# Two-layer conditioned transformer with three attention or retention branches

A Trainium2 kernel in Tile, and a series of changes to it. Each change is traced through the code, then its result is given.

The host packs every weight block into a stream of 128 by 1024 units. load_to() brings the units in by DMA on SP into "raw" or "p4" slots, and split_to() turns each weight except the modulation weights into a high and a low float32r part in "p4" tiles, so that mm3() can use three matmuls per product. go() runs a list of items, each a group of matmuls into PSUM banks of tags "pj", "S", "T" and "O" usually followed by an evacuation, with delayed side steps in between. The first item, start_item(), runs begin() under its own manual_schedule and interleaves the modulation matmuls, the norm and the first six projections. Tile derives the semaphores from the accesses and gives each tile a slot of its tag at its first write, in code order within the tag; build() also fixes the order of SP.

## The inputs

The reference program's inputs, by name, type and shape:

~~~text
x: float32 [1, 256, 1024]
c: float32 [1, 1024]
ctx: float32 [1, 256, 1024]
c_ctx: float32 [1024]
w_ada: float32 [2, 1024, 6144]
b_ada: float32 [2, 6144]
norm1_g: float32 [2, 1024]
norm2_g: float32 [2, 1024]
w_in: float32 [2, 1024, 12288]
qn_g: float32 [2, 128]
kn_g: float32 [2, 128]
sink: float32 [2, 8]
ret_logit: float32 [2, 2, 4]
ret_norm_g: float32 [2, 2048]
w_pa: float32 [2, 1024, 1024]
w_pb: float32 [2, 1024, 1024]
w_pc: float32 [2, 2048, 1024]
w_o: float32 [2, 1024, 1024]
w_ff1: float32 [2, 1024, 4096]
w_ff2: float32 [2, 4096, 1024]
final_g: float32 [1024]
~~~

## The kernel

This version passes the check below. Parts that the changes do not touch are left out, as marked.

~~~python
import numpy as np
import concourse.bass as bass
import concourse.tile as tile
from concourse import mybir
F32 = mybir.dt.float32
F32R = mybir.dt.float32r
I32 = mybir.dt.int32
AF = mybir.ActivationFunctionType
ALU = mybir.AluOpType
AX = mybir.AxisListType
P = 128
D = 1024
KT = D // P
LAT = 256
CTX = 256
TOK = LAT + CTX
DEPTH = 2
GRID_W = 64
EPS = 1e-6
NEG = -1e30
HD = 128
C_HEADS = 4
FF = 4 * D
A_Q, A_K, A_V = 0, 1024, 1280
B_Q, B_K, B_V = 1536, 2560, 2816
C_Q, C_K, C_V, C_G = 3072, 4096, 5120, 7168
G_A, G_B, G_C = 9216, 10240, 11264
N_UNITS = DEPTH * 200 + 16 + 32 + 48
RAW_BUFS = 4
AHEAD = 3
WARM = 26
S_BADA = 0
S_N1 = S_BADA + DEPTH * 48
S_N2 = S_N1 + DEPTH * 8
S_FG = S_N2 + DEPTH * 8
S_QN = S_FG + 8
S_KN = S_QN + DEPTH
S_C = S_KN + DEPTH
S_RN = S_C + 16
S_SINK = S_RN + DEPTH * 16
S_LOGIT = S_SINK + DEPTH * 8
S_N = S_LOGIT + DEPTH * 8
T_ID = 0
T_SEL = 128
T_COSA = T_SEL + 2
T_SINA, T_COSC, T_SINC = T_COSA + 256, T_COSA + 512, T_COSA + 768
T_D = T_COSA + 1024
T_N = T_D + 384
class Pair:
    def __init__(self, h, l):
        self.h, self.l = h, l
    def cols(self, a, b):
        return Pair(self.h[:, a:b], self.l[:, a:b])
class Unit:
    def __init__(self, kind, mat, layer, ks, col):
        self.desc = (kind, mat, layer, tuple(ks), col)
        self.raw = self.pair = None
        self.tag = "raw"
class Item:
    def __init__(self, units, run, split=True, need=None):
        self.units, self.run, self.split, self.need = units, run, split, need
class Builder:
    def __init__(self, tc, stream, xT, small, tabs, out, pools):
        self.tc, self.nc = tc, tc.nc
        self.T, self.S, self.V = tc.nc.tensor, tc.nc.scalar, tc.nc.vector
        self.stream, self.xT, self.small_d, self.tabs_d, self.out = stream, xT, small, tabs, out
        self.pool, self.stp, self.ps, self.const = pools
        self.units = []
        self.items = []
        self.side = []
        self.now = 0
        self.forced = 0
        self.limit = 2
    def s2(self, dt=F32, shape=(128, 512), name="s2"):
        return self.pool.tile(list(shape), dt, tag="s2", name=name)
    def p4(self, shape=(128, 2, 512), name="p4"):
        return self.pool.tile(list(shape), F32R, tag="p4", name=name)
    def st(self, n, name="st"):
        return self.stp.tile([128, 8], F32, tag="st", name=name)[:, 0:n]
    def bank(self, tag, name=None):
        return self.ps.tile([128, 512], F32, tag=tag, name=name or tag)
    def pair(self, n):
        if n == TOK:
            t = self.p4(name="pair")
        else:
            t = self.s2(F32R, (128, 2, 256), name="pairs")
        return Pair(t[:, 0, 0:n], t[:, 1, 0:n])
    def split(self, pair, src):
        self.S.activation(out=pair.h, in_=src, func=AF.Copy)
        self.V.tensor_tensor(out=pair.l, in0=src, in1=pair.h.bitcast(F32), op=ALU.subtract)
    def mm3(self, out, w, x, first, last):
        mm = self.T.matmul
        mm(out, lhsT=w.h, rhs=x.h, start=first, stop=False)
        mm(out, lhsT=w.h, rhs=x.l, start=False, stop=False)
        mm(out, lhsT=w.l, rhs=x.h, start=False, stop=last)
    def rsqrt(self, src, n, mult):
        V = self.V
        ms, y, a = self.st(n), self.st(n), self.st(n)
        V.tensor_scalar(out=ms, in0=src, scalar1=mult, scalar2=EPS, op0=ALU.mult, op1=ALU.add)
        V.tensor_scalar(out=y.bitcast(I32), in0=ms.bitcast(I32), scalar1=1, scalar2=None, op0=ALU.logical_shift_right)
        V.tensor_scalar(out=y.bitcast(I32), in0=y.bitcast(I32), scalar1=-1, scalar2=0x5F3759DF, op0=ALU.mult, op1=ALU.add)
        for _ in range(3):
            V.tensor_tensor(out=a, in0=y, in1=y, op=ALU.mult)
            V.scalar_tensor_tensor(out=a, in0=a, scalar=-0.5, in1=ms, op0=ALU.mult, op1=ALU.mult)
            V.scalar_tensor_tensor(out=y, in0=a, scalar=1.5, in1=y, op0=ALU.add, op1=ALU.mult)
        return y
    def col_stats(self, sq, n, bank="S"):
        ps = self.bank(bank, "stat")
        for t in range(n // 128):
            self.T.matmul(ps[:, t:t + 1], lhsT=sq[:, t * 128:(t + 1) * 128], rhs=self.ones[:, 0:1], start=True, stop=True)
        return ps[:, 0:n // 128]
    def spread(self, r, n, bank="S"):
        dg = self.s2(name="diag")
        R = self.bank(bank, "R")
        for t in range(n // 128):
            c = slice(t * 128, (t + 1) * 128)
            self.V.tensor_scalar(out=dg[:, c], in0=self.ident, scalar1=r[:, t:t + 1], scalar2=None, op0=ALU.mult)
            self.T.matmul(R[:, c], lhsT=self.ones, rhs=dg[:, c], start=True, stop=True)
        return R
    def load_to(self, n):
        n = min(n, len(self.units))
        while self.loaded < n:
            u = self.units[self.loaded]
            u.raw = self.pool.tile([128, 1024], F32, tag=u.tag, name="raw")
            self.nc.sync.dma_start(out=u.raw, in_=self.stream[self.loaded])
            self.loaded += 1
    def split_to(self, n):
        n = min(n, len(self.units))
        while self.done < n:
            u = self.units[self.done]
            self.load_to(self.done + 1)
            if u.split:
                H, L = self.p4((128, 1024), "wh"), self.p4((128, 1024), "wl")
                u.pair = Pair(H, L)
                self.split(u.pair, u.raw)
            self.done += 1
            self.load_to(self.done + RAW_BUFS)
    def push(self, fn, delay=None, cond=None):
        self.side.append((self.now + (self.delay if delay is None else delay), cond, fn))
    def side_step(self, force=False):
        for i, (t, cond, fn) in enumerate(self.side):
            if (force or t <= self.now) and (cond is None or cond()):
                del self.side[i]
                fn()
                return True
        return False
class Layers(Builder):
    def setup(self):
        nc, V, S, T = self.nc, self.V, self.S, self.T
        c = self.const
        self.small = c.tile([128, S_N], F32, name="small")
        self.tabs = c.tile([128, T_N], F32, name="tabs")
        nc.sync.dma_start(out=self.small[:, 0:S_RN], in_=self.small_d[:, 0:S_RN])
        self.X = []
        self.load_x()
        nc.scalar.dma_start(out=self.tabs[:, 0:T_COSA], in_=self.tabs_d[:, 0:T_COSA])
        self.ident = self.tabs[:, T_ID:T_ID + 128]
        self.sel = self.tabs[:, T_SEL:T_SEL + 2]
        self.dist = self.tabs[:, T_D:T_D + 384]
        self.cosA, self.sinA = self.tabs[:, T_COSA:T_COSA + 256], self.tabs[:, T_SINA:T_SINA + 256]
        self.cosC, self.sinC = self.tabs[:, T_COSC:T_COSC + 256], self.tabs[:, T_SINC:T_SINC + 256]
        self.ones = c.tile([128, 128], F32, name="ones")
        V.memset(self.ones, 1.0)
        warm = self.bank("T", "warm")
        for _ in range(WARM):
            T.matmul(warm[:, 0:128], lhsT=self.ones, rhs=self.ones, start=True, stop=True)
        self.sT = c.tile([128, 8, 32], F32, name="sT")
        V.memset(self.sT, 0.0)
        cc = self.small[:, S_C:S_C + 16]
        th = c.tile([128, 16], F32, name="th")
        S.activation(out=th, in_=cc, func=AF.Tanh, scale=0.5)
        V.scalar_tensor_tensor(out=th, in0=th, scalar=1.0, in1=cc, op0=ALU.add, op1=ALU.mult)
        V.tensor_scalar(out=self.sT[:, :, 0:2], in0=th.rearrange("p (k r) -> p k r", r=2), scalar1=0.5, scalar2=None, op0=ALU.mult)
        self.mods = [c.tile([128, 6, 8, 2], F32, name=f"mods{l}") for l in range(DEPTH)]
        self.G = [c.tile([128, 2, 8, 2], F32, name=f"G{l}") for l in range(DEPTH)]
        self.g1h = [c.tile([128, 8, 2], F32, name=f"g1h{l}") for l in range(DEPTH)]
    def load_tables(self):
        self.nc.sync.dma_start(out=self.tabs[:, T_COSA:T_N], in_=self.tabs_d[:, T_COSA:T_N])
        self.nc.sync.dma_start(out=self.small[:, S_RN:S_N], in_=self.small_d[:, S_RN:S_N])
    def setup_late(self):
        V, S, c = self.V, self.S, self.const
        self.mask = c.tile([128, 384], F32, name="mask")
        m2 = self.s2()[:, 0:384]
        V.tensor_scalar(out=m2, in0=self.dist, scalar1=128.0, scalar2=NEG, op0=ALU.is_gt, op1=ALU.mult)
        V.tensor_scalar(out=self.mask, in0=self.dist, scalar1=-128.0, scalar2=NEG, op0=ALU.is_lt, op1=ALU.mult)
        V.tensor_tensor(out=self.mask, in0=self.mask, in1=m2, op=ALU.add)
        self.gnh = c.tile([128, DEPTH * 16], F32, name="gnh")
        V.tensor_scalar(out=self.gnh, in0=self.small[:, S_RN:S_RN + DEPTH * 16], scalar1=0.5, scalar2=None, op0=ALU.mult)
        self.nsink = c.tile([128, DEPTH * 8], F32, name="nsink")
        V.tensor_scalar(out=self.nsink, in0=self.small[:, S_SINK:S_SINK + DEPTH * 8], scalar1=-1.0, scalar2=None, op0=ALU.mult)
        n = DEPTH * 8
        x = self.small[:, S_LOGIT:S_LOGIT + n]
        t = [c.tile([128, n], F32, name=f"ls{i}") for i in range(4)]
        self.lg = c.tile([128, n], F32, name="lg")
        self.nlg = c.tile([128, n], F32, name="nlg")
        self.lg256 = c.tile([128, n], F32, name="lg256")
        V.scalar_tensor_tensor(out=t[0], in0=x, scalar=-1.0, in1=x, op0=ALU.mult, op1=ALU.min)
        S.activation(out=t[0], in_=t[0], func=AF.Exp)
        V.tensor_scalar(out=t[1], in0=t[0], scalar1=2.0, scalar2=None, op0=ALU.add)
        V.reciprocal(out=t[1], in_=t[1])
        V.tensor_tensor(out=t[1], in0=t[1], in1=t[0], op=ALU.mult)
        V.tensor_tensor(out=t[2], in0=t[1], in1=t[1], op=ALU.mult)
        V.tensor_scalar(out=t[3], in0=t[2], scalar1=1.0 / 19, scalar2=None, op0=ALU.mult)
        for d in (17, 15, 13, 11, 9, 7, 5, 3):
            V.scalar_tensor_tensor(out=t[3], in0=t[3], scalar=1.0 / d, in1=t[2], op0=ALU.add, op1=ALU.mult)
        V.scalar_tensor_tensor(out=t[3], in0=t[3], scalar=1.0, in1=t[1], op0=ALU.add, op1=ALU.mult)
        V.tensor_scalar(out=t[0], in0=x, scalar1=0.0, scalar2=None, op0=ALU.min)
        V.scalar_tensor_tensor(out=self.lg, in0=t[3], scalar=-2.0, in1=t[0], op0=ALU.mult, op1=ALU.add)
        V.tensor_scalar(out=self.nlg, in0=self.lg, scalar1=-1.0, scalar2=None, op0=ALU.mult)
        V.tensor_scalar(out=self.lg256, in0=self.lg, scalar1=256.0, scalar2=None, op0=ALU.mult)
    def load_x(self):
        self.X = [self.s2(name=f"x{k}") for k in range(KT)]
        for k in range(KT):
            self.nc.sync.dma_start(out=self.X[k], in_=self.xT[k])
    def bada(self, l, md):
        return self.small[:, S_BADA + l * 48 + md * 8:S_BADA + l * 48 + md * 8 + 8]
    def ada_fine(self, l, k, units):
        T, V = self.T, self.V
        ps = self.bank("S", "adaf")
        for j, u in enumerate(units):
            for i in range(4):
                T.matmul(ps[32 * i:32 * i + 32, 0:256], lhsT=self.sT[:, 4 * j + i, :], rhs=u.raw[:, i * 256:(i + 1) * 256],
                         start=(j == 0), stop=(j == 1), tile_position=(0, 32 * i))
        cp = self.s2(name="adac")
        V.tensor_copy(out=cp[:, 0:256], in_=ps[:, 0:256])
        return ps, cp
    def ada_fine_end(self, l, k, ps, cp):
        T, V = self.T, self.V
        for c in range(2):
            T.matmul(ps[:, 256 + 2 * c:258 + 2 * c], lhsT=cp[:, c * 128:(c + 1) * 128], rhs=self.sel, start=True, stop=True)
        for md in range(2):
            V.tensor_scalar(out=self.mods[l][:, md, k, :], in0=ps[:, 256 + 2 * md:258 + 2 * md], scalar1=self.bada(l, md)[:, k:k + 1],
                            scalar2=None, op0=ALU.add)
        self.ada_gain(l, 0, k)
    def ada_gain(self, l, which, k):
        o = (S_N1, S_N2)[which] + l * 8 + k
        self.V.tensor_scalar(out=self.G[l][:, which, k, :], in0=self.mods[l][:, 1 + 3 * which, k, :], scalar1=1.0,
                             scalar2=self.small[:, o:o + 1], op0=ALU.add, op1=ALU.mult)
    def ada_items(self, l, md, bank):
        hold = {}
        def step(k, u):
            def run():
                T, V = self.T, self.V
                if k == 0:
                    hold["ps"] = self.bank(bank, "ada")
                ps = hold["ps"]
                for i in range(4):
                    T.matmul(ps[32 * i:32 * i + 32, 0:256], lhsT=self.sT[:, k, :], rhs=u.raw[:, i * 256:(i + 1) * 256],
                             start=(k == 0), stop=(k == 7), tile_position=(0, 32 * i))
                self.prefetch()
                if k == 7:
                    cp = self.s2(name="adac")
                    V.tensor_copy(out=cp[:, 0:256], in_=ps[:, 0:256])
                    self.push(lambda: end(cp, ps))
            return run
        def end(cp, ps):
            T, V = self.T, self.V
            for c in range(2):
                T.transpose(ps[:, 256 + c * 128:256 + (c + 1) * 128], cp[:, c * 128:(c + 1) * 128], self.ident)
            for c in range(2):
                src = ps[:, 256 + c * 128:256 + (c + 1) * 128].rearrange("p (i q) -> p i q", q=32)
# ... lines 262 to 270 left out
            self.ada_done.add((l, md))
        return [Item([u], step(k, u), split=False) for k in range(8) for u in [Unit("AR", "w_ada", l, [k], md * 1024)]]
    def prefetch(self):
        self.split_to(self.at + AHEAD)
    def acc_begin(self):
        self.acc, self.nr, self.nR = {}, {}, {}
    def acc_add(self, k, a, b):
        x, n = self.X[k][:, a:b], b - a
        if a not in self.acc:
            self.acc[a] = self.s2(name="acc")[:, 0:n]
            self.S.activation(out=self.acc[a], in_=x, func=AF.Square)
        else:
            sq = self.s2(name="sq")[:, 0:n]
            self.S.activation(out=sq, in_=x, func=AF.Square)
            self.V.tensor_tensor(out=self.acc[a], in0=self.acc[a], in1=sq, op=ALU.add)
    def norm_stat(self, a, b):
        n = b - a
        self.nr[a] = self.rsqrt(self.col_stats(self.acc[a], n), n // 128, 1.0 / D)
    def norm_spread(self, a, b):
        if a not in self.nr:
            self.norm_stat(a, b)
        if a not in self.nR:
            self.nR[a] = self.spread(self.nr[a], b - a)
        return self.nR[a]
    def make_h(self, l, which, k, a, b, n):
        V, S, R = self.V, self.S, self.nR[a]
        t = self.s2(name="ht")
        V.tensor_tensor(out=t[:, a:b], in0=self.X[k][:, a:b], in1=R[:, 0:b - a], op=ALU.mult)
        G, sh = self.G[l][:, which, k], self.mods[l][:, 3 * which, k]
        if a < LAT:
            e = min(b, LAT)
            S.activation(out=t[:, a:e], in_=t[:, a:e], func=AF.Identity, scale=G[:, 0:1], bias=sh[:, 0:1])
        if b > LAT:
            e = max(a, LAT)
            V.tensor_scalar(out=t[:, e:b], in0=t[:, e:b], scalar1=G[:, 1:2], scalar2=sh[:, 1:2], op0=ALU.mult, op1=ALU.add)
        if a == 0:
            self.h[k] = self.pair(n)
        self.split(self.h[k].cols(a, b), t[:, a:b])
    def f_item(self, mat, l, ks, col, xs, n, evac, need=None, tag="pj"):
        u = Unit("F", mat, l, ks, col)
        def run():
            ps = self.bank(tag)
            for i in range(len(ks)):
                self.f_mm(ps, u, i, xs(i), 0, n, len(ks))
            self.prefetch()
            evac(ps[:, 0:n])
        it = Item([u], run, need=need)
        it.f = (u, len(ks), n, evac, xs)
        return it
    def f_mm(self, ps, u, i, x, a, b, nk):
        w = u.pair.cols(i * 128, (i + 1) * 128)
        self.mm3(ps[:, a:b], w, x.cols(a, b), i == 0, i == nk - 1)
    def group_item(self, its, prepare, parts):
        units = [u for it in its for u in it.units]
        tags = ["pj", "pj", "pj", "T", "T", "O"]
        def run():
            pss = [self.bank(tags[i]) for i in range(len(its))]
            for a, b in parts:
                for k in range(KT):
                    prepare(k, a, b)
                    for it, ps in zip(its, pss):
                        u, nk, n, _, _ = it.f
                        if a < n:
                            self.f_mm(ps, u, k, self.h[k], a, min(b, n), nk)
            self.prefetch()
            for it, ps in zip(its, pss):
                it.f[3](ps[:, 0:it.f[2]])
        return Item(units, run)
    def start_item(self, its, fine):
        units = [u for it in its for u in it.units]
        order = fine[0] + units[:3] + fine[1] + fine[2] + units[3:] + [u for f in fine[3:] for u in f]
        for u in [u for f in fine[:6] for u in f]:
            u.tag = "p4"
        tags = ["pj", "pj", "pj", "T", "T", "O"]
        def run():
            with self.tc.manual_schedule():
                begin()
            self.setup_late()
            self.prefetch()
            for it, ps in zip(its, pss):
                it.f[3](ps[:, 0:it.f[2]])
        pss = []
        def begin():
            pss.extend(self.bank(t) for t in tags)
            self.load_to(10)
            self.acc_begin()
            for i in range(KT):
                self.acc_add(i, 0, TOK)
            ada = {0: self.ada_fine(0, 0, fine[0])}
            self.norm_stat(0, TOK)
            self.split_to(4)
            self.load_to(14)
            self.load_tables()
            self.load_to(18)
            self.ada_fine_end(0, 0, *ada[0])
            ada[1] = self.ada_fine(0, 1, fine[1])
            self.norm_spread(0, TOK)
            self.ada_fine_end(0, 1, *ada[1])
            self.make_h(0, 0, 0, 0, TOK, TOK)
            self.split_to(5)
            for k in range(KT + 1):
                if k + 1 < KT:
                    self.make_h(0, 0, k + 1, 0, TOK, TOK)
                if k + 2 < KT:
                    self.split_to(12 if k == 0 else 12 + 2 * k)
                    ada[k + 2] = self.ada_fine(0, k + 2, fine[k + 2])
                for i in range(6):
                    kk = k - (i >= 3)
                    if i == 3 and k + 2 < KT:
                        self.ada_fine_end(0, k + 2, *ada[k + 2])
                    if 0 <= kk < KT:
                        u, nk, n, _, _ = its[i].f
                        self.f_mm(pss[i], u, kk, self.h[kk], 0, TOK, nk)
        it = Item(units, run)
        it.order = order
        return it
    def split_item(self, its, parts, evac, hooks):
        units = [u for it in its for u in it.units]
        tags = ["pj", "pj", "pj", "T", "T", "O"]
        def run():
            pss = [self.bank(tags[i]) for i in range(len(its))]
            for a, b in parts:
                for i, (it, ps) in enumerate(zip(its, pss)):
                    u, nk, n, _, xs = it.f
                    for k in range(nk):
                        self.f_mm(ps, u, k, xs(k), a, b, nk)
                    evac(it, ps, a, b)
                    if a == parts[-1][0] and i in hooks:
                        hooks[i]()
            self.prefetch()
        return Item(units, run, need=its[0].need)
    def v_items(self, l, col, dst):
        us = [Unit("V", "w_in", l, range(4 * j, 4 * j + 4), col) for j in range(2)]
        hold = {}
        def step(j):
            def run():
                if j == 0:
                    hold["b"] = [self.bank("pj") for _ in range(2)]
                u = us[j]
                for tt in range(4):
                    o = hold["b"][tt // 2][:, (tt % 2) * 256:(tt % 2) * 256 + 256]
                    for i in range(4):
                        h = self.h[4 * j + i].cols(tt * 128, (tt + 1) * 128)
                        self.mm3(o, h, u.pair.cols(i * 256, (i + 1) * 256), j == 0 and i == 0 and tt % 2 == 0, j == 1 and i == 3 and tt % 2 == 1)
                self.prefetch()
                if j == 1:
                    for b in range(2):
                        self.split(dst(b), hold["b"][b].rearrange("p (t c) -> p t c", t=2))
            return run
        return [Item([us[j]], step(j)) for j in range(2)]
    def rope_c(self, x1, x2):
        V = self.V
        t, u = self.s2(name="rc"), self.s2(name="rc2")
        a, b = x1[:, 0:LAT], x2[:, 0:LAT]
        V.tensor_tensor(out=t[:, 0:256], in0=a, in1=self.cosC, op=ALU.mult)
        V.tensor_tensor(out=t[:, 256:512], in0=b, in1=self.sinC, op=ALU.mult)
        V.tensor_tensor(out=u[:, 0:256], in0=a, in1=self.sinC, op=ALU.mult)
        V.tensor_tensor(out=u[:, 256:512], in0=b, in1=self.cosC, op=ALU.mult)
        V.tensor_tensor(out=a, in0=t[:, 0:256], in1=t[:, 256:512], op=ALU.subtract)
        V.tensor_tensor(out=b, in0=u[:, 0:256], in1=u[:, 256:512], op=ALU.add)
    def c_head(self, l, h, nq):
        S, V, T = self.S, self.V, self.T
        st = {"k": [None] * 2, "q": [None] * 2, "g": [None] * 4, "v": 0}
        o = {"c": h, "st": st}
        def kq_evac(key, half, n, last):
            def evac(ps):
# ... lines 437 to 439 left out
                if half == 1:
                    self.rope_c(*st[key])
                    for i in range(2):
                        p = self.pair(n)
                        self.split(p, st[key][i])
                        st[key][i] = p
                    if last:
# ... lines 447 to 449 left out
        def g_evac(e):
            def evac(ps):
                t = self.s2(name="sg")[:, 0:nq]
                S.activation(out=t, in_=ps, func=AF.Tanh, scale=0.5)
                V.scalar_tensor_tensor(out=t, in0=t, scalar=1.0, in1=ps, op0=ALU.add, op1=ALU.mult)
                st["g"][e] = t
            return evac
        st["vt"] = [None, None]
        def v_dst(c):
            def dst(b):
                if c == 0:
                    st["vt"][b] = (self.p4((128, 2, 512), "vh"), self.p4((128, 2, 512), "vl"))
                st["v"] += 1
                H, L = st["vt"][b]
                return Pair(H[:, :, c * 256:(c + 1) * 256], L[:, :, c * 256:(c + 1) * 256])
            return dst
# ... lines 466 to 491 left out
        def pv_step(b):
            ss = self.st(2)
            pss = []
            for x in range(2):
# ... lines 496 to 498 left out
                for j in js:
                    H, L = st["vt"][j // 2]
# ... lines 501 to 525 left out
        K = range(KT)
# ... lines 527 to 531 left out
    def y_gate(self, h):
        return None if h < 2 else (lambda: self.pc01_done)
    def c_decay(self, l, h, st):
        S, V = self.S, self.V
        f, b = (l * 2 + 0) * 4 + h, (l * 2 + 1) * 4 + h
        lgf, lgb = self.lg[:, f:f + 1], self.lg[:, b:b + 1]
        LL = self.const_d.tile([128, 384], F32, tag="LL", name="LL")
        LC = self.const_d.tile([128, 384], F32, tag="LC", name="LC")
# ... lines 540 to 551 left out
    def rope_ab(self, x):
        V = self.V
        r = self.s2(name="rp")
        a = x[:, 0:LAT]
        V.tensor_tensor(out=r[:, 0:256], in0=a, in1=self.cosA, op=ALU.mult)
        V.tensor_tensor(out=r[0:64, 256:512], in0=a[64:128], in1=self.sinA[64:128], op=ALU.mult)
        V.tensor_tensor(out=r[64:128, 256:512], in0=a[0:64], in1=self.sinA[0:64], op=ALU.mult)
        V.tensor_tensor(out=a, in0=r[:, 0:256], in1=r[:, 256:512], op=ALU.add)
    def ab_kv(self, l, br):
        S, V = self.S, self.V
# ... lines 562 to 576 left out
        def k_norm(g, x, sq):
            r = self.rsqrt(self.col_stats(sq, TOK, "O"), 4, 1.0 / HD)
            self.push(lambda: k_norm2(g, x, r))
        def k_norm2(g, x, r):
            R = self.spread(r, TOK, "O")
            V.tensor_tensor(out=x, in0=x, in1=R, op=ALU.mult)
            k_done(g, x)
        def k_done(g, x):
            p = self.pair(TOK)
            self.split(p, x)
            kv["k"][g] = p
        def v_dst(b):
            t = self.p4((128, 2, 2, 256), "vab")
            kv["v"][b] = Pair(t[:, 0], t[:, 1])
            return kv["v"][b]
# ... lines 592 to 596 left out
    def ab_head(self, l, br, h, nq, kv):
        S, V, T = self.S, self.V, self.T
# ... lines 599 to 701 left out
    def layer(self, l):
        S, V, T = self.S, self.V, self.T
# ... lines 704 to 706 left out
        K = range(KT)
        hx = lambda i: self.h[i]
        def start():
            self.h = [None] * KT
            self.l = l
            self.yc = [None] * 16
            self.yab = {"A": [None] * 8, "B": [None] * 8}
            self.pc01_done = False
            self.y = [None] * KT
            self.gate = {}
            self.delay = 1 if full else 2
        def gate_item(name, col, m):
            def evac(ps):
                t = self.s2(name="gate")[:, 0:nq]
                S.activation(out=t, in_=ps, func=AF.Tanh, scale=0.5)
                self.gate[name, m] = t
            return self.f_item("w_in", l, K, col + m * 128, hx, nq, evac)
        def y_tile(m):
            if full:
                self.y[m] = self.s2(name="y")
            else:
                self.y[m] = self.X[m][:, LAT:TOK]
            return self.y[m]
        def pc_item(half, m):
            def evac(ps):
                if half == 0:
                    S.activation(out=y_tile(m), in_=ps, func=AF.Copy)
                    if m == 7:
                        self.pc01_done = True
                else:
                    V.tensor_tensor(out=self.y[m], in0=ps, in1=self.y[m], op=ALU.add)
                    V.scalar_tensor_tensor(out=self.y[m], in0=self.gate["c", m], scalar=1.0, in1=self.y[m], op0=ALU.add, op1=ALU.mult)
            e0 = half * 8
            return self.f_item("w_pc", l, range(e0, e0 + 8), m * 128, lambda i: self.yc[e0 + i], nq, evac,
                               need=lambda: all(self.yc[e0:e0 + 8]))
        def pab_item(br, m):
            def evac(ps):
                t = self.s2(name="pab")[:, 0:nq]
                V.scalar_tensor_tensor(out=t, in0=self.gate[br, m], scalar=1.0, in1=ps, op0=ALU.add, op1=ALU.mult)
                V.tensor_tensor(out=self.y[m], in0=self.y[m], in1=t, op=ALU.add)
                if br == "B":
                    p = self.pair(nq)
                    self.split(p, self.y[m])
                    self.y[m] = p
            return self.f_item("w_pa" if br == "A" else "w_pb", l, K, m * 128, lambda i: self.yab[br][i], nq, evac,
                               need=lambda: all(self.yab[br]))
        parts = [(0, LAT), (LAT, TOK)] if full else [(0, LAT)]
        def resid(m, ps, gain, a, b):
            for r in range(2):
                c, d = max(a, r * LAT), min(b, (r + 1) * LAT)
                if c < d:
                    V.scalar_tensor_tensor(out=self.X[m][:, c:d], in0=ps[:, c:d], scalar=gain[:, m, r:r + 1], in1=self.X[m][:, c:d],
                                           op0=ALU.mult, op1=ALU.add)
        def wo_part(m, ps, a, b):
            resid(m, ps, self.g1h[l], a, b)
            if m == 0 and a == 0:
                self.acc_begin()
            self.acc_add(m, a, b)
        def wo_item(m):
            def evac(ps):
                for a, b in parts:
                    wo_part(m, ps, a, b)
            it = self.f_item("w_o", l, K, m * 128, lambda i: self.y[i], nq, evac, need=lambda: (l, 2) in self.ada_done)
            it.m = m
            return it
        C = [self.c_head(l, h, nq) for h in range(C_HEADS)]
        kvA, kvB = self.ab_kv(l, "A"), self.ab_kv(l, "B")
        qA = [self.ab_head(l, "A", h, nq, kvA) for h in range(8)]
        qB = [self.ab_head(l, "B", h, nq, kvB) for h in range(8)]
        ga, gb, gc = ([gate_item(n, c, m) for m in range(8)] for n, c in (("A", G_A), ("B", G_B), ("c", G_C)))
        pa, pb = ([pab_item(n, m) for m in range(8)] for n in "AB")
        pc = [[pc_item(i, m) for m in range(8)] for i in range(2)]
        wo = [wo_item(m) for m in range(8)]
        def prep1(k, a, b):
            if k == 0:
                self.norm_spread(a, b)
            self.make_h(l, 0, k, a, b, TOK)
        if full:
            seq1 = C[0]["kq"] + C[0]["g"][:2]
        else:
            seq1 = C[0]["kq"][:2] + kvA["kit"] + kvB["kit"]
        if l == 0:
            fine = [[Unit("AF", "w_ada", 0, range(4 * j, 4 * j + 4), k * 128) for j in range(2)] for k in range(KT)]
            g1 = self.start_item(seq1, fine)
        else:
            g1 = self.group_item(seq1, prep1, [(0, LAT), (LAT, TOK)])
        run0 = g1.run
        def run1():
            start()
            run0()
        g1.run = run1
        add([g1])
        seq = []
        for h in range(C_HEADS):
            s = C[h]["kq"] + C[h]["g"] + C[h]["v"]
            if h == 2:
                s = C[h]["kq"] + C[h]["g"] + pc[0] + C[h]["v"]
            seq += [it for it in s if it not in seq1]
        seq += [it for it in kvA["kit"] + kvA["vit"] + kvB["kit"] + kvB["vit"] if it not in seq1]
        for m in range(8):
            seq += [gc[m], pc[1][m]]
        seq += [qA[0], qA[1], ga[0], qA[2], qA[3], ga[1], qA[4], qA[5], ga[2], qA[6], qA[7], ga[3], ga[4], ga[5], ga[6], ga[7]]
        seq += pa
        seq += [qB[0], qB[1], gb[0], qB[2], qB[3], gb[1], qB[4], qB[5], gb[2], qB[6], qB[7], gb[3], gb[4], gb[5], gb[6], gb[7]]
        if full:
            r = pb[0].run
            def with_x():
                self.load_x()
                r()
            pb[0].run = with_x
        hooks = {1: lambda: self.norm_stat(0, LAT), 2: lambda: self.norm_spread(0, LAT)}
        if full:
            wo[4:] = [self.split_item(wo[4:], parts, lambda it, ps, a, b: wo_part(it.m, ps, a, b), hooks)]
        seq += pb + wo
        if l == 0:
            ada = [it for md in (2, 4, 3, 5) for it in self.ada_items(0, md, "O")]
            out = []
            for i, it in enumerate(seq):
                out.append(it)
                if i % 1 == 0 and ada and i < 40:
                    out.append(ada.pop(0))
            assert not ada
            seq = out
        add(seq)
        hid = {}
        def ff1_item(c, i):
            def evac(ps):
                t = self.s2(name="rl")[:, 0:nq]
                S.activation(out=t, in_=ps, func=AF.Relu)
                S.activation(out=t, in_=t, func=AF.Square)
                hid[i] = self.pair(nq)
                self.split(hid[i], t)
            return self.f_item("w_ff1", l, K, (c * 8 + i) * 128, hx, nq, evac)
        def ff2_item(c, m):
            def evac(ps):
                if c < 3:
                    resid(m, ps, self.mods[l][:, 5], 0, nq)
                else:
                    for a, b in parts:
                        ff2_part(m, ps, a, b)
            it = self.f_item("w_ff2", l, range(c * 8, c * 8 + 8), m * 128, lambda i: hid[i], nq, evac)
            it.m = m
            return it
        def ff2_part(m, ps, a, b):
            resid(m, ps, self.mods[l][:, 5], a, b)
            if m == 0 and a == 0:
                self.acc_begin()
            self.acc_add(m, a, b)
        def prep2(k, a, b):
            if k == 0:
                self.norm_spread(a, b)
            self.make_h(l, 1, k, a, b, nq)
        f1 = [[ff1_item(c, i) for i in range(8)] for c in range(4)]
        f2 = [[ff2_item(c, m) for m in range(8)] for c in range(4)]
        seq = [self.group_item(f1[0][:6], prep2, parts)] + f1[0][6:] + f2[0]
        for c in range(1, 4):
            seq += f1[c] + f2[c]
        if full:
            seq[-4:] = [self.split_item(f2[3][4:], parts, lambda it, ps, a, b: ff2_part(it.m, ps, a, b), hooks)]
        if full:
            ada = [it for md in (1, 0, 2, 4, 3, 5) for it in self.ada_items(l + 1, md, "S")]
            out = []
            for it in seq:
                out.append(it)
                if ada:
                    out.append(ada.pop(0))
            assert not ada
            seq = out
        add(seq)
    def finish(self):
        V = self.V
        for a, b in ((0, LAT),):
            R = self.norm_spread(a, b)
            for k in range(KT):
                t = self.s2(name="out")[:, 0:LAT]
                V.scalar_tensor_tensor(out=t, in0=self.X[k][:, a:b], scalar=self.small[:, S_FG + k:S_FG + k + 1], in1=R[:, 0:LAT],
                                       op0=ALU.mult, op1=ALU.mult)
                self.nc.sync.dma_start(out=self.out[k, :, a:b], in_=t)
    def go(self):
        self.ada_done = set()
        self.setup()
        for l in range(DEPTH):
            self.layer(l)
        for it in self.items:
            for u in getattr(it, "order", it.units):
                u.split = it.split and u.desc[0] != "AF"
                self.units.append(u)
            it.end = len(self.units)
        self.loaded = self.done = 0
        for it in self.items:
            while it.need and not it.need():
                self.forced += 1
                assert self.side_step(force=True), "a dependence that nothing meets"
            self.at = it.end
            if not hasattr(it, "order"):
                self.split_to(it.end)
            it.run()
            for _ in range(self.limit):
                if not self.side_step():
                    break
            self.now += 1
        while self.side:
            assert self.side_step(force=True)
        self.finish()
        assert self.done == len(self.units) == N_UNITS, (self.done, len(self.units))
        return [u.desc for u in self.units]
def build(nc, stream, xT, small, tabs, out):
    with tile.TileContext(nc) as tc:
        with tc.tile_pool(name="const", bufs=1) as const, tc.tile_pool(name="main", bufs=1) as pool, \
                tc.tile_pool(name="st", bufs=24) as stp, \
                tc.tile_pool(name="ps", bufs=1, space=bass.MemoryType.PSUM) as ps, \
                tc.manual_schedule(engines={mybir.EngineType.SP}):
            b = Layers(tc, stream, xT, small, tabs, out, (_Main(pool), stp, _Psum(ps), const))
            b.const_d = const
            order = b.go()
            print("forced side steps:", b.forced, "free", tile.free_sbuf_bytes_per_partition(tc))
    return order
class _Main:
    BUFS = {"s2": 30, "p4": 32, "raw": RAW_BUFS}
    def __init__(self, pool):
        self.pool = pool
    def tile(self, shape, dt, tag, name, bufs=None):
        return self.pool.tile(shape, dt, tag=tag, name=name, bufs=self.BUFS[tag])
class _Psum(_Main):
    BUFS = {"pj": 3, "S": 2, "T": 2, "O": 1}
def _tables():
    t = np.zeros((128, T_N), np.float32)
    pos = np.arange(LAT)
    row, col = (pos // GRID_W).astype(np.float32), (pos % GRID_W).astype(np.float32)
    def angles(dim):
        n = dim // 4
        inv = np.float32(10000.0) ** (-np.arange(n, dtype=np.float32) / np.float32(n))
        return np.concatenate([row[:, None] * inv, col[:, None] * inv], axis=-1).astype(np.float32).T
    a = angles(HD)
    ca, sa = np.cos(a, dtype=np.float32), np.sin(a, dtype=np.float32)
    t[:, T_COSA:T_COSA + 256] = np.concatenate([ca, ca])
    t[:, T_SINA:T_SINA + 256] = np.concatenate([sa, -sa])
    a = angles(256)
    t[:, T_COSC:T_COSC + 256] = np.cos(a, dtype=np.float32)
    t[:, T_SINC:T_SINC + 256] = np.sin(a, dtype=np.float32)
    t[:, T_D:T_D + 384] = np.arange(384)[None, :] - 128 - np.arange(128)[:, None]
    t[:, T_ID:T_ID + 128] = np.eye(128)
    for j in range(4):
        t[32 * j, T_SEL] = t[32 * j + 1, T_SEL + 1] = 1.0
    return t
def _pack(desc, ins):
    kind, mat, l, ks, col = desc
    w = ins[mat][l]
    if kind == "AR":
        return w[ks[0] * 128:(ks[0] + 1) * 128, col:col + 1024]
    rows = [w[k * 128:(k + 1) * 128] for k in ks]
    if kind == "F":
        return np.concatenate([r[:, col:col + 128] for r in rows], axis=1)
    if kind == "V":
        return np.concatenate([r[:, col:col + 256] for r in rows], axis=1)
    return np.concatenate([r[:, c:c + 128] for r in rows for c in (col, 1024 + col)], axis=1)
def kernel(**ins):
    import concourse.bacc as bacc
    from concourse.bass_utils import run_bass_kernel_spmd
    ins = {k: np.asarray(v) for k, v in ins.items()}
    nc = bacc.Bacc("TRN2", target_bir_lowering=False, num_devices=1, dynamic_dma_scratch_size=1024)
    def dram(name, shape, kind="ExternalInput"):
        return nc.dram_tensor(name, shape, F32, kind=kind).ap()
    xT = np.concatenate([ins["x"][0], ins["ctx"][0]], axis=0).T.reshape(KT, P, TOK)
    tile_cols = lambda a, n: a.reshape(n, 128).T
    bc = lambda a: np.broadcast_to(a.reshape(1, -1), (128, a.size))
    cc = np.stack([tile_cols(ins["c"][0], 8), tile_cols(ins["c_ctx"], 8)], axis=2).reshape(128, 16)
    small = np.concatenate([
        tile_cols(ins["b_ada"], DEPTH * 48), tile_cols(ins["norm1_g"], DEPTH * 8), tile_cols(ins["norm2_g"], DEPTH * 8),
        tile_cols(ins["final_g"], 8), tile_cols(ins["qn_g"], DEPTH), tile_cols(ins["kn_g"], DEPTH),
        cc, tile_cols(ins["ret_norm_g"], DEPTH * 16), bc(ins["sink"]), bc(ins["ret_logit"])], axis=1)
    arrays = {"x_t": xT, "small": small, "tabs": _tables()}
    order = build(nc, dram("stream", (N_UNITS, 128, 1024)), dram("x_t", xT.shape), dram("small", small.shape),
                  dram("tabs", arrays["tabs"].shape), dram("out", (KT, P, LAT), "ExternalOutput"))
    arrays["stream"] = np.stack([_pack(d, ins) for d in order])
    arrays = {k: np.ascontiguousarray(v) for k, v in arrays.items()}
    r = run_bass_kernel_spmd(nc, [arrays], core_ids=[0])
    return np.ascontiguousarray(r.results[0]["out"].reshape(D, LAT).T)[None]
~~~

## The check

Each version is built for the chip and then run in the instruction-level simulator with its race detector on. The run must end, and the outputs must be finite and agree with the reference within bounds. A version can fail by a data race (a PSUM bank conflict among them), a semaphore race, a deadlock, NaN or inf, wrong values, a read of memory that it has not written, or a refusal by the build. The simulator fills memory that was never written with NaN and refuses most reads of bytes that still belong to an earlier tile. Tile gives a tile its slot at its first write; tiles of one tag take their slots in the order in which the code first writes them, while other ready work may be reordered; a deadlock over slots is found when the kernel is built.

## Change 1, to the kernel above

~~~diff
--- before.py
+++ after.py
@@ -359,9 +359,6 @@
             ada = {0: self.ada_fine(0, 0, fine[0])}
             self.norm_stat(0, TOK)
             self.split_to(4)
-            self.load_to(14)
-            self.load_tables()
-            self.load_to(18)
             self.ada_fine_end(0, 0, *ada[0])
             ada[1] = self.ada_fine(0, 1, fine[1])
             self.norm_spread(0, TOK)
@@ -914,8 +911,7 @@
     with tile.TileContext(nc) as tc:
         with tc.tile_pool(name="const", bufs=1) as const, tc.tile_pool(name="main", bufs=1) as pool, \
                 tc.tile_pool(name="st", bufs=24) as stp, \
-                tc.tile_pool(name="ps", bufs=1, space=bass.MemoryType.PSUM) as ps, \
-                tc.manual_schedule(engines={mybir.EngineType.SP}):
+                tc.tile_pool(name="ps", bufs=1, space=bass.MemoryType.PSUM) as ps:
             b = Layers(tc, stream, xT, small, tabs, out, (_Main(pool), stp, _Psum(ps), const))
             b.const_d = const
             order = b.go()
~~~

The change deletes load_to(14), load_tables() and load_to(18) from the middle of begin(), and drops the SP manual_schedule from build. Two things are to be checked: whether the columns of tabs from T_COSA and of small from S_RN are written before setup_late and the rope functions read them, and whether split_to loads every fine unit before ada_fine reads its u.raw.

The deleted `self.load_tables()` held the DMAs that write `self.tabs[:, T_COSA:T_N]`, columns 130 to 1537, and `self.small[:, S_RN:S_N]`, columns 156 to 219. setup() writes `self.tabs[:, 0:T_COSA]` and `self.small[:, 0:S_RN]`. After begin(), setup_late() computes m2 from `self.dist`, which is tabs from T_D = 1154. Those columns hold no data, so the simulator meets NaN bytes that were never written. This read stands first in setup_late() and has no producer to wait for. The reads of small for gnh, nsink and the logits, and of cosC and sinC in rope_c(), have the same fault further on. A chip would compute the mask from whatever SBUF held.

The fine units are sound. `load_to(10)` brings units 0 to 9, which covers fine[0] to fine[2]. At k = 0 `split_to(12)` loads through unit 15, and each later k takes two more units, which are not split, up to `split_to(22)` at k = 5 for units 20 and 21. Every `u.raw` exists before ada_fine() reads it. The missing tables decide.

Verdict: it reads memory that it has not written, or goes out of bounds.

Result: the version read memory that it had not written, or went out of bounds.

~~~text
RuntimeError: Attempt to read data for sbuf tensor tabs_68 (id: 7) accessed memory that's uninitialized
~~~

## Change 2, to the kernel above

~~~diff
--- before.py
+++ after.py
@@ -898,7 +898,9 @@
                 self.forced += 1
                 assert self.side_step(force=True), "a dependence that nothing meets"
             self.at = it.end
-            if not hasattr(it, "order"):
+            if getattr(it, "raw_units", None):
+                self.split_to(2)
+            else:
                 self.split_to(it.end)
             it.run()
             for _ in range(self.limit):
@@ -914,8 +916,7 @@
     with tile.TileContext(nc) as tc:
         with tc.tile_pool(name="const", bufs=1) as const, tc.tile_pool(name="main", bufs=1) as pool, \
                 tc.tile_pool(name="st", bufs=24) as stp, \
-                tc.tile_pool(name="ps", bufs=1, space=bass.MemoryType.PSUM) as ps, \
-                tc.manual_schedule(engines={mybir.EngineType.SP}):
+                tc.tile_pool(name="ps", bufs=1, space=bass.MemoryType.PSUM) as ps:
             b = Layers(tc, stream, xT, small, tabs, out, (_Main(pool), stp, _Psum(ps), const))
             b.const_d = const
             order = b.go()
~~~

The change replaces the go() test on "order" with one on raw_units, which selects split_to(2) or split_to(it.end), and drops the SP manual_schedule from build. Two things are to be checked: whether loads that split_to issues past the first item can wait for "raw" slots held by fine[6] and fine[7] without blocking begin(), and whether the "p4" slots hold fine, the split weights and h together.

`Item` stores units, run, split and need, and start_item() adds `it.order`, so `getattr(it, "raw_units", None)` gives None and the first item takes `self.split_to(it.end)` with it.end = 22. Its `self.load_to(self.done + RAW_BUFS)` reaches unit 25. Units 18 to 21, fine[6] and fine[7], take "raw" slots left by split weights, and units 22 to 25 wait until ada_fine() reads those four at k = 4 and k = 5. begin()'s load_to() and split_to() calls find loaded = 26 and done = 22 and return. Its remaining SP work is load_tables(), whose columns setup_late() reads after begin(). TensorE therefore reaches both ada_fine() calls without units 22 to 25 or the tables, and the four loads follow. Dropping the SP manual_schedule only removes ordering; accesses stay tracked and the slots of a tag still go in code order.

For "p4", fine[0] to fine[5] are 12 tiles, six split weights make 12 more, and the eight pair(TOK) tiles of h make 32, equal to the 32 slots even if none were released. The next "wh" comes from prefetch() after begin(), when the fine tiles have been read. Both places hold.

Verdict: it passes the check.

Result: the version passed the check.

## Change 3, to the kernel above

This one passes the check and is taken as given; later changes start from it.

~~~diff
--- before.py
+++ after.py
@@ -874,14 +874,13 @@
             seq = out
         add(seq)
     def finish(self):
-        V = self.V
-        for a, b in ((0, LAT),):
-            R = self.norm_spread(a, b)
-            for k in range(KT):
-                t = self.s2(name="out")[:, 0:LAT]
-                V.scalar_tensor_tensor(out=t, in0=self.X[k][:, a:b], scalar=self.small[:, S_FG + k:S_FG + k + 1], in1=R[:, 0:LAT],
-                                       op0=ALU.mult, op1=ALU.mult)
-                self.nc.sync.dma_start(out=self.out[k, :, a:b], in_=t)
+        R = self.norm_spread(0, LAT)
+        for a, b in ((0, 4), (4, 6), (6, 8)):
+            t = self.pool.tile([128, 4, LAT], F32, tag="p4", name="out")
+            for k in range(a, b):
+                self.V.scalar_tensor_tensor(out=t[:, k - a], in0=self.X[k][:, 0:LAT], scalar=self.small[:, S_FG + k:S_FG + k + 1],
+                                            in1=R[:, 0:LAT], op0=ALU.mult, op1=ALU.mult)
+            self.nc.sync.dma_start(out=self.out[:, a:b], in_=t[:, 0:b - a])
     def go(self):
         self.ada_done = set()
         self.setup()
@@ -922,7 +921,7 @@
             print("forced side steps:", b.forced, "free", tile.free_sbuf_bytes_per_partition(tc))
     return order
 class _Main:
-    BUFS = {"s2": 30, "p4": 32, "raw": RAW_BUFS}
+    BUFS = {"s2": 27, "p4": 32, "raw": RAW_BUFS}
     def __init__(self, pool):
         self.pool = pool
     def tile(self, shape, dt, tag, name, bufs=None):
@@ -977,8 +976,8 @@
         cc, tile_cols(ins["ret_norm_g"], DEPTH * 16), bc(ins["sink"]), bc(ins["ret_logit"])], axis=1)
     arrays = {"x_t": xT, "small": small, "tabs": _tables()}
     order = build(nc, dram("stream", (N_UNITS, 128, 1024)), dram("x_t", xT.shape), dram("small", small.shape),
-                  dram("tabs", arrays["tabs"].shape), dram("out", (KT, P, LAT), "ExternalOutput"))
+                  dram("tabs", arrays["tabs"].shape), dram("out", (P, KT, LAT), "ExternalOutput"))
     arrays["stream"] = np.stack([_pack(d, ins) for d in order])
     arrays = {k: np.ascontiguousarray(v) for k, v in arrays.items()}
     r = run_bass_kernel_spmd(nc, [arrays], core_ids=[0])
-    return np.ascontiguousarray(r.results[0]["out"].reshape(D, LAT).T)[None]
+    return np.ascontiguousarray(r.results[0]["out"].transpose(2, 1, 0).reshape(1, LAT, D))
~~~

## Change 4, on top of change 3

~~~diff
--- before.py
+++ after.py
@@ -921,7 +921,7 @@
             print("forced side steps:", b.forced, "free", tile.free_sbuf_bytes_per_partition(tc))
     return order
 class _Main:
-    BUFS = {"s2": 27, "p4": 32, "raw": RAW_BUFS}
+    BUFS = {"s2": 23, "p4": 32, "raw": RAW_BUFS}
     def __init__(self, pool):
         self.pool = pool
     def tile(self, shape, dt, tag, name, bufs=None):
~~~

The change lowers the "s2" entry of _Main.BUFS from 27 slots to 23 and touches nothing else. Two things are to be checked: whether the X tiles from load_x, the y tiles and the B gates, live together at pb[0], leave a slot for the "pab" tile, and whether the second layer's 256-column pairs fit beside X and the gates.

When `with_x()` runs in the first layer, the eight "y" tiles from y_tile() are live, because each pb[m] still adds to `self.y[m]`. The eight B gates are live too: gb[0] to gb[7] all precede pb in seq, and each is read in pab_item's evac. `self.load_x()` then writes x0 to x7 ahead of `r()`. That makes 24 tiles for 23 slots: 16 plus x0 to x6 fill them, and x7's load waits.

gate["B", 0] is last read by the instruction that writes the "pab" tile, itself an "s2" tile that follows x7 in code order and has no slot either. y[0] is read after that, and the X tiles are needed by resid() in wo, further on. So x7 waits for a gate, the gate for "pab", and "pab" for x7. pb[0], pb[1] and pb[2] keep the three "pj" banks unevacuated, so pb[3] gets none.

The second layer works on these same X tiles and is written after this point, so its pairs are never placed. The build ends in a deadlock.

Verdict: it deadlocks.

Result: the version deadlocked.

~~~text
DeadlockException: Deadlock detected!
Tile LL_12801 (needed by I-12804, InstTensorScalarPtr from kernel.py::541) is waiting for a slot of tag 'LL' (without tag= or offset=, a tile's tag is its name) of pool 'const' (bufs=1); all of that tag's slots are held by LL_12098.
Tile LC_12802 (needed by I-12810, InstActivation from kernel.py::547) is waiting for a slot of tag 'LC' (without tag= or offset=, a tile's tag is its name) of pool 'const' (bufs=1); all of that tag's slots are held by LC_12099.
[cut]
~~~
